# Compressed-branch scores for the prompt: block-diagonal key tile, full-height matmuls and the matching softmax read

A Trainium2 kernel in raw Bass, reviewed for correctness before it was run.

## The reference

~~~python
import math, functools
import jax, jax.numpy as jnp
from jax import lax
import numpy as np
D_MODEL = 1024
BATCH = 1
SEQ = 512
DEPTH = 1
DEC_BATCH = 8
DEC_SEQ = 8
PAST_LEN = 256
PAGE_SIZE = 128
N_HEADS = 8
N_KV = 2
GROUP = N_HEADS // N_KV
HEAD_DIM = 64
ATTN_W = N_HEADS * HEAD_DIM
KV_W = N_KV * HEAD_DIM
CMP_LEN = 32
CMP_STRIDE = 16
SEL_LEN = 64
N_SEL = 8
WINDOW = 512
Q_BLOCK = 128
FORCE_BONUS = 1000.0
CONV_CH = D_MODEL // 2
CONV_WIDTH = 31
D_FF = 2816
FFN_CONV_WIDTH = 3
IN_W = ATTN_W + 6 * KV_W + 3 * N_HEADS + 2 * CONV_CH + 2 * D_MODEL
EPS = 1e-6
NEG = -1e30
TINY = 1e-30
kernel_name = "nsa_conformer_gated_hybrid_step"
def rmsnorm(x, g):
    x32 = x.astype(jnp.float32)
    y = x32 * lax.rsqrt(jnp.mean(x32 * x32, -1, keepdims=True) + EPS) * g.astype(jnp.float32)
    return y.astype(x.dtype)
def layernorm(x, g, b):
    x32 = x.astype(jnp.float32)
    mu = jnp.mean(x32, -1, keepdims=True)
    xc = x32 - mu
    var = jnp.mean(xc * xc, -1, keepdims=True)
    return (xc * lax.rsqrt(var + EPS) * g.astype(jnp.float32) + b.astype(jnp.float32)).astype(x.dtype)
def masked_softmax(s, mask):
    s = jnp.where(mask, s.astype(jnp.float32), NEG)
    m = jnp.max(s, -1, keepdims=True)
    e = jnp.where(mask, jnp.exp(s - m), 0.0)
    return e / jnp.maximum(jnp.sum(e, -1, keepdims=True), TINY)
def causal_dwconv(u_ext, w, b):
    C = u_ext.shape[-1]
    y = lax.conv_general_dilated(u_ext, w[:, None, :], (1,), 'VALID',
                                 dimension_numbers=('NWC', 'WIO', 'NWC'), feature_group_count=C)
    return y + b
def compress_blocks(k, w, b):
    B, T, G, HD = k.shape
    n_cmp = (T - CMP_LEN) // CMP_STRIDE + 1
    idx = (jnp.arange(n_cmp) * CMP_STRIDE)[:, None] + jnp.arange(CMP_LEN)[None, :]
    blk = jnp.transpose(k[:, idx], (0, 1, 3, 2, 4)).reshape(B, n_cmp, G, CMP_LEN * HD)
    return blk @ w + b
def sel_blocks(k):
    B, T, G, HD = k.shape
    n_slc = -(-T // SEL_LEN)
    k = jnp.pad(k, ((0, 0), (0, n_slc * SEL_LEN - T), (0, 0), (0, 0)))
    return jnp.transpose(k.reshape(B, n_slc, SEL_LEN, G, HD), (0, 3, 1, 2, 4))
def cmp_to_sel_map(n_cmp, n_slc):
    s = jnp.arange(n_cmp) * CMP_STRIDE
    e = s + CMP_LEN - 1
    js = jnp.arange(n_slc) * SEL_LEN
    je = js + SEL_LEN - 1
    return ((s[:, None] <= je[None, :]) & (e[:, None] >= js[None, :])).astype(jnp.float32)
def nsa_core(q, t, gates, kcmp, vcmp, cmp_end, sel_map, ks_blk, vs_blk, kw, vw, kw_pos):
    B, Tq = q.shape[:2]
    q = q * (HEAD_DIM ** -0.5)
    s_c = jnp.einsum('bqgrd,bngd->bqgrn', q, kcmp)
    p_c = masked_softmax(s_c, (cmp_end[None, :] <= t[:, None])[None, :, None, None, :])
    o_c = jnp.einsum('bqgrn,bngd->bqgrd', p_c.astype(vcmp.dtype), vcmp)
    imp = jnp.einsum('bqgrn,nj->bqgj', p_c, sel_map)
    n_slc = sel_map.shape[1]
    jb = jnp.arange(n_slc)
    cur = (t // SEL_LEN)[:, None]
    valid = (jb[None, :] * SEL_LEN) <= t[:, None]
    forced = (jb[None, :] == 0) | (jb[None, :] == cur) | (jb[None, :] == cur - 1)
    score = jnp.where(valid[None, :, None, :],
                      imp + FORCE_BONUS * forced[None, :, None, :].astype(jnp.float32), -1.0)
    n_top = min(N_SEL, n_slc)
    _, sel = lax.top_k(score, n_top)
    bi = jnp.arange(B)[:, None, None, None]
    gi = jnp.arange(N_KV)[None, None, :, None]
    k_s = ks_blk[bi, gi, sel]
    v_s = vs_blk[bi, gi, sel]
    kpos = sel[..., None] * SEL_LEN + jnp.arange(SEL_LEN)
    mask_s = (kpos <= t[None, :, None, None, None]).reshape(B, Tq, N_KV, 1, n_top * SEL_LEN)
    s_s = jnp.einsum('bqgrd,bqgnkd->bqgrnk', q, k_s).reshape(B, Tq, N_KV, GROUP, n_top * SEL_LEN)
    p_s = masked_softmax(s_s, mask_s).reshape(B, Tq, N_KV, GROUP, n_top, SEL_LEN)
    o_s = jnp.einsum('bqgrnk,bqgnkd->bqgrd', p_s.astype(v_s.dtype), v_s)
    dt = t[:, None] - kw_pos[None, :]
    mask_w = ((dt >= 0) & (dt <= WINDOW) & (kw_pos >= 0)[None, :])[None, :, None, None, :]
    s_w = jnp.einsum('bqgrd,bkgd->bqgrk', q, kw)
    p_w = masked_softmax(s_w, mask_w)
    o_w = jnp.einsum('bqgrk,bkgd->bqgrd', p_w.astype(vw.dtype), vw)
    return (gates[:, :, 0][..., None] * o_c + gates[:, :, 1][..., None] * o_s
            + gates[:, :, 2][..., None] * o_w)
def nsa_prompt(q, gates, kc, vc, ks, vs, kw, vw, phi):
    w_pk, b_pk, w_pv, b_pv = phi
    B, S = q.shape[:2]
    kcmp = compress_blocks(kc, w_pk, b_pk)
    vcmp = compress_blocks(vc, w_pv, b_pv)
    n_cmp = kcmp.shape[1]
    cmp_end = jnp.arange(n_cmp) * CMP_STRIDE + (CMP_LEN - 1)
    ks_blk = sel_blocks(ks)
    vs_blk = sel_blocks(vs)
    sel_map = cmp_to_sel_map(n_cmp, ks_blk.shape[2])
    kw_pad = jnp.pad(kw, ((0, 0), (WINDOW, 0), (0, 0), (0, 0)))
    vw_pad = jnp.pad(vw, ((0, 0), (WINDOW, 0), (0, 0), (0, 0)))
    nb = S // Q_BLOCK
    qb = q.reshape(B, nb, Q_BLOCK, N_KV, GROUP, HEAD_DIM).swapaxes(0, 1)
    gb = gates.reshape(B, nb, Q_BLOCK, 3, N_KV, GROUP).swapaxes(0, 1)
    def one_block(args):
        q_i, g_i, i = args
        start = i * Q_BLOCK
        t = start + jnp.arange(Q_BLOCK)
        kw_i = lax.dynamic_slice_in_dim(kw_pad, start, WINDOW + Q_BLOCK, axis=1)
        vw_i = lax.dynamic_slice_in_dim(vw_pad, start, WINDOW + Q_BLOCK, axis=1)
        kw_pos = start - WINDOW + jnp.arange(WINDOW + Q_BLOCK)
        return nsa_core(q_i, t, g_i, kcmp, vcmp, cmp_end, sel_map, ks_blk, vs_blk, kw_i, vw_i, kw_pos)
    o = lax.map(one_block, (qb, gb, jnp.arange(nb)))
    o = o.swapaxes(0, 1).reshape(B, S, ATTN_W)
    win = jnp.stack([kw, vw], 2)[:, -WINDOW:]
    return o, win
def nsa_sample(q, gates, kc, vc, ks, vs, kw, vw, phi, past, win_buf):
    w_pk, b_pk, w_pv, b_pv = phi
    P = past.shape[1]
    WB = win_buf.shape[1]
    Tq = q.shape[1]
    kc_all = jnp.concatenate([past[:, :, 0], kc], 1)
    vc_all = jnp.concatenate([past[:, :, 1], vc], 1)
    ks_all = jnp.concatenate([past[:, :, 2], ks], 1)
    vs_all = jnp.concatenate([past[:, :, 3], vs], 1)
    kcmp = compress_blocks(kc_all, w_pk, b_pk)
    vcmp = compress_blocks(vc_all, w_pv, b_pv)
    n_cmp = kcmp.shape[1]
    cmp_end = jnp.arange(n_cmp) * CMP_STRIDE + (CMP_LEN - 1)
    ks_blk = sel_blocks(ks_all)
    vs_blk = sel_blocks(vs_all)
    sel_map = cmp_to_sel_map(n_cmp, ks_blk.shape[2])
    new_w = jnp.stack([kw, vw], 2)
    win_all = jnp.concatenate([win_buf, new_w], 1)
    kw_pos = P - WB + jnp.arange(WB + Tq)
    t = P + jnp.arange(Tq)
    o = nsa_core(q, t, gates, kcmp, vcmp, cmp_end, sel_map, ks_blk, vs_blk,
                 win_all[:, :, 0], win_all[:, :, 1], kw_pos)
    return o.reshape(q.shape[0], Tq, ATTN_W), win_all[:, -WINDOW:]
def mixer_inputs(z, w_in):
    B, T = z.shape[:2]
    sizes = [ATTN_W] + [KV_W] * 6 + [3 * N_HEADS, 2 * CONV_CH]
    cuts = [int(c) for c in np.cumsum(sizes)]
    pieces = jnp.split(z @ w_in, cuts, axis=-1)
    q = pieces[0].reshape(B, T, N_KV, GROUP, HEAD_DIM)
    kc, vc, ks, vs, kw, vw = [p.reshape(B, T, N_KV, HEAD_DIM) for p in pieces[1:7]]
    g_nsa = jax.nn.sigmoid(pieces[7]).reshape(B, T, 3, N_KV, GROUP)
    u2 = pieces[8]
    u = u2[..., :CONV_CH] * jax.nn.sigmoid(u2[..., CONV_CH:])
    g_mrg = jax.nn.sigmoid(pieces[9]).reshape(B, T, 2, D_MODEL)
    return q, kc, vc, ks, vs, kw, vw, g_nsa, u, g_mrg
def conformer_conv(u, hist, conv_w, conv_b, ln_g, ln_b):
    ext = jnp.concatenate([hist, u], 1)
    y = jax.nn.silu(layernorm(causal_dwconv(ext, conv_w, conv_b), ln_g, ln_b))
    return y, ext[:, -(CONV_WIDTH - 1):]
def conv_ffn(z, hist, w_up, cw, cb, w_down):
    ext = jnp.concatenate([hist, z @ w_up], 1)
    h = causal_dwconv(ext, cw, cb)
    g, v = jnp.split(h, 2, axis=-1)
    return (jax.nn.gelu(g, approximate=True) * v) @ w_down, ext[:, -(FFN_CONV_WIDTH - 1):]
def trunk_layer(x, attend, conv_hist, ffn_hist, g_mix_pre, g_mix_post, g_ffn_pre, g_ffn_post, w_in,
                w_attn_out, conv_w, conv_b, conv_ln_g, conv_ln_b, w_conv_out, w_out, w_up,
                ffn_conv_w, ffn_conv_b, w_down):
    z = rmsnorm(x, g_mix_pre)
    q, kc, vc, ks, vs, kw, vw, g_nsa, u, g_mrg = mixer_inputs(z, w_in)
    o_attn, win_state = attend(q, g_nsa, kc, vc, ks, vs, kw, vw)
    o_conv, conv_state = conformer_conv(u, conv_hist, conv_w, conv_b, conv_ln_g, conv_ln_b)
    h = (g_mrg[:, :, 0] * (o_attn @ w_attn_out) + g_mrg[:, :, 1] * (o_conv @ w_conv_out)) @ w_out
    x = x + rmsnorm(h, g_mix_post)
    f, ffn_state = conv_ffn(rmsnorm(x, g_ffn_pre), ffn_hist, w_up, ffn_conv_w, ffn_conv_b, w_down)
    x = x + rmsnorm(f, g_ffn_post)
    kv_rows = jnp.stack([kc, vc, ks, vs], 2)
    return x, kv_rows, win_state, conv_state, ffn_state
def setup_inputs(seed: int = 0) -> dict:
    key = jax.random.key(seed)
    ks = list(jax.random.split(key, 32))
    f32 = jnp.float32
    def nrm(k, shape, scale):
        return jax.random.normal(k, shape, f32) * scale
    n_pages = PAST_LEN // PAGE_SIZE
    n_used = DEC_BATCH * n_pages
    n_phys = n_used + max(1, n_used // 4)
    win_buf = min(WINDOW, PAST_LEN)
    page_table = jax.random.permutation(ks[0], n_phys)[:n_used].reshape(DEC_BATCH, n_pages).astype(jnp.int32)
    return {
        "x_prompt": nrm(ks[1], (BATCH, SEQ, D_MODEL), 1.0),
        "x_sample": nrm(ks[2], (DEC_BATCH, DEC_SEQ, D_MODEL), 1.0),
        "cache_kv": nrm(ks[3], (DEPTH, n_phys, PAGE_SIZE, 4, N_KV, HEAD_DIM), 1.0),
        "state_kv_win": nrm(ks[4], (DEPTH, DEC_BATCH, win_buf, 2, N_KV, HEAD_DIM), 1.0),
        "state_conv": nrm(ks[5], (DEPTH, DEC_BATCH, CONV_WIDTH - 1, CONV_CH), 0.5),
        "state_ffn": nrm(ks[6], (DEPTH, DEC_BATCH, FFN_CONV_WIDTH - 1, 2 * D_FF), 1.0),
        "page_table": page_table,
        "norm_mix_pre": 1.0 + nrm(ks[7], (DEPTH, D_MODEL), 0.05),
        "norm_mix_post": 1.0 + nrm(ks[8], (DEPTH, D_MODEL), 0.05),
        "norm_ffn_pre": 1.0 + nrm(ks[9], (DEPTH, D_MODEL), 0.05),
        "norm_ffn_post": 1.0 + nrm(ks[10], (DEPTH, D_MODEL), 0.05),
        "w_in": nrm(ks[11], (DEPTH, D_MODEL, IN_W), D_MODEL ** -0.5),
        "w_phi_k": nrm(ks[12], (DEPTH, CMP_LEN * HEAD_DIM, HEAD_DIM), (CMP_LEN * HEAD_DIM) ** -0.5),
        "b_phi_k": nrm(ks[13], (DEPTH, HEAD_DIM), 0.02),
        "w_phi_v": nrm(ks[14], (DEPTH, CMP_LEN * HEAD_DIM, HEAD_DIM), (CMP_LEN * HEAD_DIM) ** -0.5),
        "b_phi_v": nrm(ks[15], (DEPTH, HEAD_DIM), 0.02),
        "w_attn_out": nrm(ks[16], (DEPTH, ATTN_W, D_MODEL), ATTN_W ** -0.5),
        "conv_w": nrm(ks[17], (DEPTH, CONV_WIDTH, CONV_CH), CONV_WIDTH ** -0.5),
        "conv_b": nrm(ks[18], (DEPTH, CONV_CH), 0.02),
        "conv_ln_g": 1.0 + nrm(ks[19], (DEPTH, CONV_CH), 0.05),
        "conv_ln_b": nrm(ks[20], (DEPTH, CONV_CH), 0.02),
        "w_conv_out": nrm(ks[21], (DEPTH, CONV_CH, D_MODEL), CONV_CH ** -0.5),
        "w_out": nrm(ks[22], (DEPTH, D_MODEL, D_MODEL), D_MODEL ** -0.5),
        "w_up": nrm(ks[23], (DEPTH, D_MODEL, 2 * D_FF), D_MODEL ** -0.5),
        "ffn_conv_w": nrm(ks[24], (DEPTH, FFN_CONV_WIDTH, 2 * D_FF), FFN_CONV_WIDTH ** -0.5),
        "ffn_conv_b": nrm(ks[25], (DEPTH, 2 * D_FF), 0.02),
        "w_down": nrm(ks[26], (DEPTH, D_FF, D_MODEL), D_FF ** -0.5),
    }
def reference(x_prompt, x_sample, cache_kv, state_kv_win, state_conv, state_ffn, page_table,
              norm_mix_pre, norm_mix_post, norm_ffn_pre, norm_ffn_post, w_in,
              w_phi_k, b_phi_k, w_phi_v, b_phi_v, w_attn_out, conv_w, conv_b, conv_ln_g, conv_ln_b,
              w_conv_out, w_out, w_up, ffn_conv_w, ffn_conv_b, w_down):
    B = x_prompt.shape[0]
    DB = x_sample.shape[0]
    xp, xs = x_prompt, x_sample
    kv_p, kv_s, win_p, win_s, conv_p, conv_s, ffn_p, ffn_s = [], [], [], [], [], [], [], []
    for l in range(DEPTH):
        lw = (norm_mix_pre[l], norm_mix_post[l], norm_ffn_pre[l], norm_ffn_post[l], w_in[l],
              w_attn_out[l], conv_w[l], conv_b[l], conv_ln_g[l], conv_ln_b[l], w_conv_out[l], w_out[l],
              w_up[l], ffn_conv_w[l], ffn_conv_b[l], w_down[l])
        phi = (w_phi_k[l], b_phi_k[l], w_phi_v[l], b_phi_v[l])
        attend_p = functools.partial(nsa_prompt, phi=phi)
        conv_h0 = jnp.zeros((B, CONV_WIDTH - 1, CONV_CH), xp.dtype)
        ffn_h0 = jnp.zeros((B, FFN_CONV_WIDTH - 1, 2 * D_FF), xp.dtype)
        xp, r_kv, r_win, r_conv, r_ffn = trunk_layer(xp, attend_p, conv_h0, ffn_h0, *lw)
        kv_p.append(r_kv); win_p.append(r_win); conv_p.append(r_conv); ffn_p.append(r_ffn)
        past = cache_kv[l][page_table].reshape(DB, -1, 4, N_KV, HEAD_DIM)
        attend_s = functools.partial(nsa_sample, phi=phi, past=past, win_buf=state_kv_win[l])
        xs, r_kv, r_win, r_conv, r_ffn = trunk_layer(xs, attend_s, state_conv[l], state_ffn[l], *lw)
        kv_s.append(r_kv); win_s.append(r_win); conv_s.append(r_conv); ffn_s.append(r_ffn)
    return (xp, xs, jnp.stack(kv_p), jnp.stack(kv_s), jnp.stack(win_p), jnp.stack(win_s),
            jnp.stack(conv_p), jnp.stack(conv_s), jnp.stack(ffn_p), jnp.stack(ffn_s))
_drawn_inputs = setup_inputs
def setup_inputs(seed=0):
    import zlib
    import numpy as np
    out = dict(_drawn_inputs(seed))
    spreads = {}
    factors = {'b_phi_k': 8.0, 'b_phi_v': 4.341, 'conv_ln_b': 3.728, 'ffn_conv_b': 3.388}
    for name, (base, spread) in spreads.items():
        noise = np.random.default_rng([zlib.crc32(name.encode()), seed]).standard_normal(out[name].shape)
        drawn = base * np.exp(spread * noise) if base else spread * noise
        out[name] = __import__('jax').numpy.asarray(drawn.astype(out[name].dtype))
    for name, factor in factors.items():
        out[name] = (out[name] * factor).astype(out[name].dtype)
    return out
~~~

## The kernel before

This version passed the check below.

Parts that the change does not touch are left out, as marked.

~~~python
from contextlib import ExitStack
import concourse.bass as bass
from concourse import mybir
F32 = mybir.dt.float32
F32R = mybir.dt.float32r
BF16 = mybir.dt.bfloat16
I32 = mybir.dt.int32
ALU = mybir.AluOpType
ACT = mybir.ActivationFunctionType
AX = mybir.AxisListType
P = 128
D = 1024
KT = D // P
SEQ = 512
DB, DT = 8, 8
NS = DB * DT
NT = SEQ + NS
TT = 5
HALF = NT // 2
PAST = 256
PAGE = 128
NPG = DB * PAST // PAGE
HEADS, KVH, G, HD = 8, 2, 4, 64
CL, CS = 32, 16
NCP = (SEQ - CL) // CS + 1
NCS = (PAST + DT - CL) // CS + 1
CC_T = SEQ + DB * PAST
NCALL = (CC_T - CL) // CS + 1
CH = 512
CT = CH // P
CW = 31
HIST = CW - 1
SB_S = HIST + DT
EXT = HIST + SEQ + DB * SB_S
FF = 2816
FT = FF // P
FW = 3
UEXT = 2 + SEQ + DB * (2 + DT)
CEXT = UEXT - 2
EPS = 1e-6
NEG = -1e30
TINY = 1e-30
OFF_KV = 512
OFF_GATE = OFF_KV + 6 * 128
OFF_GLU = OFF_GATE + 24
OFF_MRG = OFF_GLU + 2 * CH
IN_W = OFF_MRG + 2 * D
ROWS = [P] * 4 + [NS]
P_FW = 0
P_CW = P_FW + FW * 2 * FT
P_FB = P_CW + CW * CT
P_CB = P_FB + 2 * FT
P_GPRE = P_CB + CT
P_GFFN = P_GPRE + KT
P_LNG = P_GFFN + KT
P_LNB = P_LNG + CT
P_ALL = P_LNB + CT
S_GLU = 0
S_KV = S_GLU + 2 * CT
S_Q = S_KV + 6
S_GATE = S_Q + 4
S_G1 = S_GATE + 1
S_G0 = S_G1 + KT
S_MRG = S_G0 + KT
S_OUT = S_MRG + KT
S_UP = S_OUT + KT
S_DOWN = S_UP + 2 * FT
S_END = S_DOWN + FT
KV_SLOT = (2, 3, 0, 4, 1, 5)
S_CMP_K = S_KV + 1
S_CST = S_KV + 5
S_CMP_V = S_Q + 1
S_TOK = S_Q
S_GTOK = S_G1 + 1
S_GSEL = S_G1 + 3
S_VC = S_G1 + 5
LN_MEAN, LN_XC, LN_SQ, LN_VAR, LN_TAKE = (13, 29), (14, 30), (15, 31), (45, 47), (46, 48)
SEQ_GROUPS = [(0, 3), (3, 3), (6, 2)]
AHEAD = 1
# ... lines 80 to 87 left out
UNITS = [(4 + hf, 0, g, c) for hf in range(2) for c in (0, 1, 2) for g in range(KVH)]
UNITS += [(i, r, g, c) for i in (3, 2, 1, 0) for r in range(G) for c in (1, 2) for g in range(KVH)]
NU = len(UNITS)
NPAIR = NU // 2
LAST = [max(n for n, u in enumerate(UNITS) if u[0] == q) for q in range(6)]
LN_ADD = (4, 6, 8, 36, 38, 40)
LN_ROOT, LN_NORM, LN_SWISH = NU, NU, NU + 6
FIRST = [min(n for n, u in enumerate(UNITS) if u[0] == q) for q in range(6)]
# ... lines 96 to 107 left out
TAPS = tap_plan()
def place(q):
    return 5 - q if q < 4 else q - 4
FILL = [(2, 2)] * 6 + [(1, 1)] * 16 + [(2, 1), (2, 1), (2, 0)] * 2 + [(2, 2)] * 10 + [(4, 4), (2, 2), (2, 2)]
# ... lines 112 to 114 left out
FILL_END = [min(p for p in range(len(FILL)) if fill_at(p, 1)[1] >= 8 * (j + 1)) for j in range(2 * KT)]
# ... lines 116 to 120 left out
def build_layer(nc, x_prompt, x_sample, cache_kv, state_kv_win, state_conv, state_ffn, page_table,
# ... lines 122 to 127 left out
    with ctx:
# ... lines 129 to 131 left out
        A = 0
        B = A + 2 * KT * NT
        C = B + 6 * 1024
        DD = C + 4 * NT
        E = DD + 6 * NT
        FV = E + TT * 768
        GK = FV + NPG * P
        H = GK + 2 * DB * PAST
        I = H + NPG * P
        J = I + 4096 + 2 * CC_T + 2 * 768
        K = J + CT * EXT + CT * NT + 8
# ... lines 143 to 212 left out
        junk3 = at("junk3", [P, D], F32, C + 2 * FT * NT + D)
        used = [K]
        def small(name, shape, dt=F32):
            cols = 1
            for d in shape[1:]:
                cols *= d
            if dt == BF16:
                cols = (cols + 1) // 2
            t = at(name, shape, dt, used[0])
            used[0] += (cols + 7) // 8 * 8
            return t
        ident = small("ident", [P, P])
# ... lines 225 to 230 left out
        rsel = small("rsel", [P, G])
        cneg = small("cneg", [P, 4, NCP])
        c01 = small("c01", [P, 4, NCP])
        mean_w = small("mean_w", [P, P])
        par = small("par", [P, P_ALL])
        bphi = small("bphi", [P, 2])
        ss = small("ss", [P, TT])
        ssh = small("ssh", [P, 2, TT])
        rstd = small("rstd", [P, TT])
        nmax = small("nmax", [P, NU])
        esum = small("esum", [P, NU])
        rinv = small("rinv", [P, NU])
        gtok = small("gtok", [P, TT, 24])
        gsel4 = small("gsel4", [P, 2, 6, G])
        gsel = small("gsel", [P, 2, 6])
        kcmp = small("kcmp", [P, NCP + DB * NCS])
        vcmpT = small("vcmpT", [P, NCP + DB * NCS])
        vcp = small("vcp", [NCP, P])
        vcs = small("vcs", [DB * NCS, P])
        qs = small("qs", [P, 2, P])
        cmax = small("cmax", [P, HEADS])
        csum = small("csum", [P, HEADS])
        cgate = small("cgate", [P, HEADS])
        ptab = small("ptab", [1, NPG], I32)
        pT3 = at("pT3", [P, 512], F32, used[0])
        sfT = small("sfT", [P, 2 * FT, 2 * DB])
        pT_at = [pT[:, 0, :], pT[:, 1, :], pT[:, 2, :], pT3[:, :]]
        assert base + 4 * used[0] <= nc.sbuf_usable_end, (base + 4 * used[0], nc.sbuf_usable_end)
        ps = ctx.enter_context(nc.psum_tensor("ps", [P, 8, 512], F32))
        pf = ps[:, :, :].rearrange("p b n -> p (b n)")
        LO = 512 - HALF
        def pair(q, a=0, b=NT, m=P):
            return pf[0:m, 1024 * q + LO + a:1024 * q + LO + b]
        def sem(name):
            return ctx.enter_context(nc.semaphore(name))
        raw_in = [sem("raw_in0"), sem("raw_in1")]
        hi_done = sem("hi_done")
        lo_done = sem("lo_done")
        slot_used = sem("slot_used")
        par_in = sem("par_in")
        scv_in = sem("scv_in")
        x_in = [sem(f"x_in{i}") for i in range(TT)]
        ptab_in = sem("ptab_in")
        bphi_in = sem("bphi_in")
        page_in = [sem("page_in0"), sem("page_in1")]
        phi_in = sem("phi_in")
        pool_init = sem("pool_init")
        const_ok = sem("const_ok")
        par_t = sem("par_t")
        par_ok = sem("par_ok")
# ... lines 281 to 298 left out
        conv_prod = sem("conv_prod")
        kv_ok = sem("kv_ok")
        cc_ok = sem("cc_ok")
        q_ok = sem("q_ok")
        gt_ok = sem("gt_ok")
        mid_t = sem("mid_t")
        gtok_ok = sem("gtok_ok")
        g1_ok = sem("g1_ok")
        g0_full = sem("g0_full")
        g0_ev = sem("g0_ev")
        ktok_t = sem("ktok_t")
        ktok_ok = sem("ktok_ok")
        cst_t = sem("cst_t")
        cst_ok = sem("cst_ok")
        cst_out = sem("cst_out")
        kv_out = sem("kv_out")
        win_out = sem("win_out")
        cmp_mm = sem("cmp_mm")
        cmp_part = sem("cmp_part")
        cmp_sum = sem("cmp_sum")
        cmp_ok = sem("cmp_ok")
        vc_t = sem("vc_t")
        vc_ok = sem("vc_ok")
        rsel_ok = sem("rsel_ok")
        gsel_mm = sem("gsel_mm")
        gsel_ok = sem("gsel_ok")
        qs_ok = sem("qs_ok")
        s_full = sem("s_full")
        nmax_ok = sem("nmax_ok")
        exp_ok = sem("exp_ok")
        rinv_ok = sem("rinv_ok")
        scaled = sem("scaled")
        pt_full = sem("pt_full")
        pt_part = sem("pt_part")
        pt_ok = sem("pt_ok")
        pt_odd = sem("pt_odd")
        pt_half = sem("pt_half")
        pv_done = sem("pv_done")
        cs_half = sem("cs_half")
        cs_full = sem("cs_full")
        cs_step = sem("cs_step")
        ce_in = sem("ce_in")
        ce_ok = sem("ce_ok")
        pc_ok = sem("pc_ok")
        pct_full = sem("pct_full")
        pct_ok = sem("pct_ok")
        oh_ok = sem("oh_ok")
        ol_ok = sem("ol_ok")
        ln_mean = sem("ln_mean")
        ln_sum = sem("ln_sum")
        ln_xc = sem("ln_xc")
        ln_sq = sem("ln_sq")
        ln_var = sem("ln_var")
        ln_step = sem("ln_step")
        ln_rs = sem("ln_rs")
        ln_xn = sem("ln_xn")
        silu_ok = sem("silu_ok")
        c_step = sem("c_step")
        m_attn = sem("m_attn")
        m_sig = sem("m_sig")
# ... lines 359 to 510 left out
        def _(pool):
            pool.sem_inc(h_mul, AHEAD)
            pool.dma_start(ptab[:, :], page_table.rearrange("b j -> (b j)").unsqueeze(0)).then_inc(ptab_in, 16)
            init = [0]
            def fill(t, v):
                pool.wait_ge(pool_init, init[0])
                nc.gpsimd.memset(t, v).then_inc(pool_init, 1)
                init[0] += 1
            def select(t, op, fillv, b0, pattern, cm):
                pool.wait_ge(pool_init, init[0])
                nc.gpsimd.affine_select(out=t, in_=t, compare_op=op, fill=fillv, base=b0, pattern=pattern,
                                        channel_multiplier=cm).then_inc(pool_init, 1)
                init[0] += 1
            fill(ident[:, :], 0.0)
            select(ident[:, :], ALU.not_equal, 1.0, 0, [[-1, P]], 1)
            pool.wait_ge(pool_init, init[0])
            nc.gpsimd.tensor_copy(identb[:, :], ident[:, :]).then_inc(const_ok, 1)
            pool.wait_ge(ptab_in, 16)
            def load_page(n):
# ... lines 530 to 537 left out
            load_page(1)
            fill(causal[:, :], 0.0)
            select(causal[:, :], ALU.is_ge, NEG, 0, [[-1, P]], 1)
            fill(rowsel[:, :, :], 1.0)
            for g in range(KVH):
                select(rowsel[g * HD:(g + 1) * HD, :, :].rearrange("k h p -> k (h p)"), ALU.is_equal, 0.0, 0,
                       [[-DT, DB], [0, G], [-1, DT]], 1)
            fill(newmask[:, :], 0.0)
            for g in range(KVH):
                rows = slice(g * HD, (g + 1) * HD)
                select(newmask[rows, :], ALU.is_ge, NEG, 0, [[-1, NS]], 1)
                select(newmask[rows, :], ALU.is_ge, NEG, DT - 1, [[DT, DB], [0, DT]], -1)
            fill(cmpmask[:, :], 0.0)
            for g in range(KVH):
                rows = slice(g * HD, (g + 1) * HD)
                select(cmpmask[rows, :], ALU.is_ge, NEG, 0, [[-DT, DB], [0, NCS]], 1)
                select(cmpmask[rows, :], ALU.is_ge, NEG, DT - 1, [[DT, DB], [0, NCS]], -1)
            fill(rselT[:, :], 1.0)
            select(rselT[:, :], ALU.is_equal, 0.0, 0, [[0, 4], [-1, G], [0, DT]], 1)
            fill(cneg[:, :, :], 0.0)
            select(cneg[:, :, :], ALU.is_ge, NEG, 1 - CL, [[P, 4], [-CS, NCP]], 1)
            fill(c01[:, :, :], 1.0)
            select(c01[:, :, :], ALU.is_ge, 0.0, 1 - CL, [[P, 4], [-CS, NCP]], 1)
            pool.wait_ge(pool_init, init[0])
            nc.gpsimd.memset(mean_w[:, :], 1.0 / CH).then_inc(const_ok, 1)
            for j, w in enumerate((w_phi_k, w_phi_v)):
                v = w[0].rearrange("(f t h) e -> h f t e", f=2, h=HD)
                for g in range(KVH):
                    for f in range(2):
                        pool.dma_start(phi[g * HD:(g + 1) * HD, j, :, f ^ g, :], v[:, f]).then_inc(phi_in, 16)
            for g in range(KVH):
                for q, b in enumerate((b_phi_k, b_phi_v)):
                    pool.dma_start(bphi[g * HD:(g + 1) * HD, q:q + 1], b[0].unsqueeze(1)).then_inc(bphi_in, 16)
            for n in range(NPG):
                pool.wait_ge(page_in[n % 2], 32 * (n // 2 + 1))
                nc.gpsimd.tensor_copy(vsel[:, n, :], page[:, n % 2, 384:512]).then_inc(vcopy, 1)
                nc.gpsimd.tensor_copy(vwin[:, n, :], page[:, n % 2, 640:768]).then_inc(vcopy, 1)
                if n + 2 < NPG:
                    load_page(n + 2)
            pool.dma_start(wins_v[:, 0:PAST, :], state_kv_win[0].rearrange("b t a g h -> b t (a g h)"))\
                .then_inc(win_out, 16)
            for j in range(2):
                pool.wait_ge(kv_ok, j + 1)
                nc.gpsimd.tensor_copy(cc[:, j, :, 0:SEQ // CS],
                                      kvT[:, KV_SLOT[j], 0:SEQ].rearrange("p (a s) -> p s a", s=CS)).then_inc(cc_ok, 1)
            for l in range(1, CW):
                pool.wait_ge(conv_prod, 2 * (l + 1))
                if l > 1:
                    pool.wait_ge(conv_3, l - 1)
                nc.gpsimd.tensor_tensor(yc[:, CT - 1, :], yc[:, CT - 1, :], cprod[:, l % 3, :], ALU.add)\
                    .then_inc(conv_3, 1)
            pool.wait_ge(gsel_ok, 1)
            for n, (q, r, g, c) in enumerate(UNITS):
                pool.wait_ge(rinv_ok, n + 1)
                gate = gtok[:, q, c * HEADS + g * G + r:c * HEADS + g * G + r + 1] if q < 4 \
                    else gsel[:, q - 4, c * KVH + g:c * KVH + g + 1]
                w = probs_at[n % 4][:, 0:width(n)]
                nc.gpsimd.tensor_scalar(w, w, rinv[:, n:n + 1], gate, ALU.mult, ALU.mult).then_inc(scaled, 1)
                if n in LN_ADD:
# ... lines 597 to 607 left out
                    nc.gpsimd.tensor_tensor(lnv[:, :], src[:, 0, :] if j % 3 == 0 else lnv[:, :], src[:, j % 3 + 1, :],
                                            ALU.add).then_inc(ln_sum, 1)
            pool.wait_ge(c_step, 2 * CT)
            pool.wait_ge(m_attn, 1)
# ... lines 612 to 646 left out
        def _(act):
# ... lines 648 to 658 left out
            def hi(s):
# ... lines 660 to 662 left out
                n = KT * 24 if s == S_GATE else 1024
                nc.scalar.copy(wh[:, s % 2, 0:n], raw[:, s % 2, 0:n]).then_inc(hi_done, 1)
            for t in range(TT + 1):
                if t < TT:
# ... lines 667 to 676 left out
                    .then_inc(scv_in, 16)
            hi(0)
            hi(1)
            act.wait_ge(par_ok, 2)
            act.wait_ge(sq_done, TT)
            for k in range(KT):
                act.wait_ge(z_full, k + 1)
                nc.scalar.activation(zh[:, k, :], pf[:, 1024 * (k % 4):1024 * (k % 4) + NT], ACT.Copy,
                                     scale=par[:, P_GPRE + k:P_GPRE + k + 1]).then_inc(zhi_ok, 1)
            def cmp_bias(j):
                dst = (kcmp, vcmpT)[j]
                act.wait_ge(cmp_sum, 2 * (j + 1))
                for g in range(KVH):
                    rows = slice(g * HD, (g + 1) * HD)
                    nc.scalar.activation(dst[rows, 0:NCP], ps[rows, 4 + g, 0:NCP], ACT.Identity,
                                         bias=bphi[rows, j:j + 1]).then_inc(cmp_ok, 1)
                    c0, nb = SEQ // CS, PAST // CS
                    nc.scalar.activation(
                        dst[rows, NCP:].rearrange("p (b n) -> p b n", n=NCS),
                        ps[rows, 4 + g, c0:c0 + DB * nb].rearrange("p (b n) -> p b n", b=DB)[:, :, 0:NCS],
                        ACT.Identity, bias=bphi[rows, j:j + 1]).then_inc(cmp_ok, 1)
            def cmp_halves(j):
                act.wait_ge(cmp_mm, 2 * (j + 1))
                if j == 0:
                    act.wait_ge(vcopy, 2 * NPG)
                else:
                    act.wait_ge(cst_out, 16 * (1 + DB))
                for g in range(KVH):
                    nc.scalar.copy(ctmp[:, g, :], ps[:, 4 + g, 0:CC_T // CS]).then_inc(cmp_part, 1)
            def state_rows_out():
                act.wait_ge(vcopy, 2 * NPG)
                act.wait_ge(cst_t, 1)
                nc.scalar.copy(cst[96:96 + HIST, 2, :], ps[0:HIST, 5, :]).then_inc(cst_ok, 1)
                for q, (_, nb) in enumerate(SEQ_GROUPS):
                    act.wait_ge(cst_t, q + 2)
                    nc.scalar.copy(cst[0:nb * SB_S, q, :], ps[0:nb * SB_S, (6, 7, 4)[q], :]).then_inc(cst_ok, 1)
                act.wait_ge(cst_ok, 4)
                act.dma_start(conv_prompt[0, 0], cst[96:96 + HIST, 2, :]).then_inc(cst_out, 16)
                for b in range(DB):
                    r0 = (b % 3) * SB_S + DT
                    act.dma_start(conv_sample[0, b], cst[r0:r0 + HIST, b // 3, :]).then_inc(cst_out, 16)
            def kv_rows(i):
                act.wait_ge(ktok_t, i + 1)
                b0 = 6 * 512
                nc.scalar.copy(ktok[0:ROWS[i], i, :], pf[0:ROWS[i], b0:b0 + 768]).then_inc(ktok_ok, 1)
            def kv_rows_out(i):
                act.wait_ge(ktok_ok, i + 1)
# ... lines 724 to 742 left out
            def cmp_exp(i):
                act.wait_ge(ce_in, i + 1)
                if i >= 1:
                    act.wait_ge(pc_ok, i)
                nc.scalar.activation(se[:, :, :], sc[:, :, :], ACT.Exp).then_inc(ce_ok, 1)
            def past(n):
                act.wait_ge(past_t, n + 1)
# ... lines 750 to 757 left out
            for s in range(S_G0):
# ... lines 759 to 767 left out
                elif s < S_Q:
                    nc.scalar.copy(kvT[:, KV_SLOT[s - S_KV], :], pair(e % 2)).then_inc(kv_ok, 1)
                elif s < S_GATE:
                    nc.scalar.mul(qT[:, s - S_Q, :], pair(e % 2), HD ** -0.5).then_inc(q_ok, 1)
                elif s == S_GATE:
                    act.wait_ge(ktok_t, TT)
# ... lines 774 to 797 left out
                if s == S_GATE:
                    act.wait_ge(q_ok, G)
                    nc.scalar.copy(qs[:, :, :].rearrange("p h (b r t) -> p (h b) r t", r=G, t=DT),
                                   qT[:, :, SEQ:NT].rearrange("p r (b t) -> p b r t", t=DT)).then_inc(qs_ok, 1)
                if s == S_GTOK:
                    act.wait_ge(mid_t, 1)
                    nc.scalar.copy(gtok[:, 0:4, :], ps[:, 5, 0:96].rearrange("p (i c) -> p i c", c=24))\
                        .then_inc(gtok_ok, 1)
                    nc.scalar.copy(gtok[0:NS, 4, :], ps[0:NS, 5, 96:120]).then_inc(gtok_ok, 1)
                if s == S_VC:
                    act.wait_ge(vc_t, 1)
                    nc.scalar.copy(vcp[:, :], ps[0:NCP, 6, 256:256 + P]).then_inc(vc_ok, 1)
                    nc.scalar.copy(vcs[:, :], ps[0:DB * NCS, 6, 384:384 + P]).then_inc(vc_ok, 1)
            def gate_out(j):
                t = j // 2
# ... lines 813 to 820 left out
                else:
                    act.wait_ge(pv_done, LAST[5] + 1)
                nc.scalar.copy(g0_at[t][:, (j % 2) * HALF:(j % 2 + 1) * HALF], ps[:, 3, 0:HALF]).then_inc(g0_ev, 1)
            act.wait_ge(cst_out, 16 * (1 + DB))
            act.wait_ge(conv_3, CW - 1)
            for n in range(NU + 7):
# ... lines 827 to 833 left out
                if 0 <= m < NU and m % 2:
# ... lines 835 to 838 left out
                    if q < 4:
                        nc.scalar.copy(pT_at[m % 4][:, 0:width(m)], ps[:, 4 + m % 2, 0:width(m)]).then_inc(pt_odd, 1)
                    elif c == 0:
                        nc.scalar.copy(pT_at[m % 4][0:DB * NCS, 0:P], ps[0:DB * NCS, 4 + m % 2, 0:P])\
                            .then_inc(pt_odd, 1)
                    else:
                        nc.scalar.copy(pT_at[m % 4][:, 0:PAST], ps[:, 4 + m % 2, 0:PAST]).then_inc(pt_half, 1)
                        nc.scalar.copy(pT_at[m % 4][0:NS, PAST:PAST + P], ps[0:NS, 4 + m % 2, PAST:PAST + P])\
                            .then_inc(pt_odd, 1)
# ... lines 848 to 901 left out
            for st in range(2, 8):
                s = S_OUT + st
                act.wait_ge(raw_in[s % 2], raw_value(s))
                act.wait_ge(slot_used, S_MRG)
                nc.scalar.copy(out_w(st)[0], raw[:, s % 2, :]).then_inc(hi_done, 1)
            def square(i, half, s_end, junk_i, done):
                if half == 1:
# ... lines 909 to 931 left out
            def z2_high(n):
# ... lines 933 to 938 left out
                if n == 3:
                    act.wait_ge(z2_ok, 3)
                nc.scalar.copy(high, src).then_inc(z2_hi, 1)
            for t in range(6):
                if t < 3:
# ... lines 944 to 966 left out
            with act.Fori(0, FT) as i:
                for j in range(2):
                    b = (S_UP + j) % 2
                    act.wait_ge(raw_in[b], 16 * i + raw_value(S_UP + j + 2))
                    act.wait_ge(slot_used, 2 * i + (S_UP + j + 1))
                    nc.scalar.copy(wh[:, b, :], raw[:, b, :]).then_inc(hi_done, 1)
                    act.wait_ge(cv_step, 6 * i + AHEAD)
                    nc.scalar.copy(u[:, j, 2:2 + SEQ], pair(j, 0, SEQ)).then_inc(u_ev[j], 1)
                    nc.scalar.copy(u[:, j, 2 + SEQ:UEXT].rearrange("p (b t) -> p b t", t=DT + 2)[:, :, 2:DT + 2],
                                   pair(j, SEQ, NT).rearrange("p (b t) -> p b t", t=DT)).then_inc(u_ev[j], 1)
                act.wait_ge(cv_step, 6 * i + 3 + AHEAD)
                nc.scalar.activation(cv[:, 0, :], cv[:, 0, :], ACT.Gelu_apprx_tanh).then_inc(act_ok, 1)
            for kc in range(FT // 2):
                hi(S_DOWN + kc + 2)
                for q in range(2 * kc, min(2 * kc + 2, 11)):
                    act.wait_ge(ul_t, q + 1)
                    nc.scalar.copy(ustage[:, q * 512:(q + 1) * 512], ps[0:18, 5 + q % 3, :]).then_inc(ul_ev, 1)
            act.wait_ge(ffn_out, 32)
            act.wait_ge(gp2_in, 16)
# ... lines 986 to 1001 left out
        def _(dve):
# ... lines 1003 to 1040 left out
            def conv_taps(done, tiles, l0, l1):
                for l in range(l0, l1):
                    for part in range(2):
                        for n, c in enumerate(tiles):
                            w, src, dst = tap(c, l, part)
                            if l == 0:
                                if part == 0 and n == 0:
                                    dve.wait_ge(hist_ok, 2 * CT)
                                    dve.wait_ge(ext0, 1)
                                    dve.wait_ge(glu_p, tiles[-1] + 1)
                                    dve.wait_ge(glu_ok, tiles[-1] + 1)
                                nc.vector.tensor_scalar(dst, src, w, par[:, P_CB + c:P_CB + c + 1], ALU.mult,
                                                        ALU.add).then_inc(done, 1)
                            else:
                                dve.wait_ge(done, (2 * (l - 1) + part) * len(tiles) + n + 1)
                                nc.vector.scalar_tensor_tensor(dst, src, w, dst, ALU.mult, ALU.add)\
                                    .then_inc(done, 1)
            cstep = [0]
            def link(ins):
                cstep[0] += 1
                ins.then_inc(cs_step, 1)
                dve.wait_ge(cs_step, cstep[0])
            def cmp_soft(i):
                dve.wait_ge(cs_full, i + 1)
                link(nc.vector.tensor_tensor(
                    sc[:, :, :], ps[:, 7, 0:HEADS * 32].rearrange("p (h n) -> p h n", n=32)[:, :, 0:NCP],
                    cneg[:, 3 - i, :].unsqueeze(1).broadcast_to([P, HEADS, NCP]), ALU.add))
                link(nc.vector.tensor_reduce(cmax[:, :], sc[:, :, :], AX.X, ALU.max))
                nc.vector.tensor_tensor(sc[:, :, :], sc[:, :, :],
                                        cmax[:, :].unsqueeze(2).broadcast_to([P, HEADS, NCP]),
                                        ALU.subtract).then_inc(ce_in, 1)
            def cmp_norm(i):
                dve.wait_ge(ce_ok, i + 1)
                if i >= 1:
                    dve.wait_ge(pct_full, 2 * i)
                link(nc.vector.tensor_tensor(se[:, :, :], se[:, :, :],
                                             c01[:, 3 - i, :].unsqueeze(1).broadcast_to([P, HEADS, NCP]), ALU.mult))
                link(nc.vector.tensor_reduce(csum[:, :], se[:, :, :], AX.X, ALU.add))
                link(nc.vector.tensor_scalar(csum[:, :], csum[:, :], TINY, None, ALU.max))
                link(nc.vector.reciprocal(csum[:, :], csum[:, :]))
                link(nc.vector.tensor_tensor(cgate[:, :], csum[:, :], gtok[:, 3 - i, 0:HEADS], ALU.mult))
                nc.vector.tensor_tensor(sm[:, :, :], se[:, :, :],
                                        cgate[:, :].unsqueeze(2).broadcast_to([P, HEADS, NCP]),
                                        ALU.mult).then_inc(pc_ok, 1)
            def cmp_turn(i, hf):
                dve.wait_ge(pct_full, 2 * i + hf + 1)
                if i >= 2:
                    dve.wait_ge(pv_done, LAST[3 - (i - 2)] + 1)
                nc.vector.tensor_copy(pcT[:, i % 2, 4 * hf:4 * hf + 4, :].rearrange("p h t -> p (h t)"),
                                      ps[0:NCP, 7, :]).then_inc(pct_ok, 1)
            for s in range(S_G0):
                if s < S_G0 - 1:
# ... lines 1093 to 1108 left out
                if s == S_GSEL:
# ... lines 1110 to 1112 left out
                    for hf in range(2):
                        nc.vector.tensor_tensor(
                            gsel4[:, hf], ps[:, 5, 128 + 32 * hf:128 + 32 * hf + 24].rearrange("p (c r) -> p c r", r=G),
                            rsel[:, :].unsqueeze(1).broadcast_to([P, 6, G]), ALU.mult).then_inc(rsel_ok, 1)
                    dve.wait_ge(rsel_ok, 3)
                    nc.vector.tensor_reduce(gsel[:, :, :].rearrange("p h c -> p (h c)"),
# ... lines 1119 to 1236 left out
            def mean_square(i, sq, pre, step):
# ... lines 1238 to 1240 left out
                nc.vector.scalar_tensor_tensor(ss[0:m, i:i + 1], ssh[0:m, 1, i:i + 1], 1.0 / D, ssh[0:m, 0, i:i + 1],
                                               ALU.mult, ALU.add).then_inc(step, 1)
                dve.wait_ge(step, 2 * i + 1)
                nc.vector.reciprocal(ss[0:m, i:i + 1], ss[0:m, i:i + 1]).then_inc(step, 1)
            def add_normed(i, src, rs, ev, ok):
# ... lines 1246 to 1248 left out
                nc.vector.scalar_tensor_tensor(x1[0:m, i, :], src[0:m, i, :], rstd[0:m, i:i + 1], x1[0:m, i, :],
                                               ALU.mult, ALU.add).then_inc(ok, 1)
            def scaled_out(i):
                dve.wait_ge(o_sq, i + 1)
# ... lines 1253 to 1258 left out
            def add_out(i):
# ... lines 1260 to 1262 left out
                nc.vector.scalar_tensor_tensor(x1[0:m, i, :], hb[0:m, i, :], rstd[0:m, i:i + 1], x1[0:m, i, :],
                                               ALU.mult, ALU.add).then_inc(x1_ok, 1)
            def mean_x1(i):
                dve.wait_ge(sq3, i + 1)
# ... lines 1267 to 1312 left out
            with dve.Fori(0, FT) as i:
                for j in range(2):
# ... lines 1315 to 1333 left out
                    nc.vector.tensor_scalar(cv[:, j, :], u[:, j, 0:CEXT], par[:, bass.ds(t + P_FW, 1)],
                                            par[:, bass.ds(t + P_FB, 1)], ALU.mult, ALU.add).then_inc(cv_step, 1)
                    for l in (1, 2):
                        dve.wait_ge(cv_step, 6 * i + 3 * j + l + AHEAD)
                        nc.vector.scalar_tensor_tensor(cv[:, j, :], u[:, j, l:l + CEXT],
                                                       par[:, bass.ds(t + P_FW + l * 2 * FT, 1)],
                                                       cv[:, j, :], ALU.mult, ALU.add).then_inc(cv_step, 1)
                dve.wait_ge(h_mul, 2 * i + 2 + AHEAD)
                nc.vector.tensor_scalar(hh[:, bass.ds(i, 1), :], hs[:, :].unsqueeze(1), 1.0, None, ALU.mult)\
# ... lines 1343 to 1362 left out
        def _(pe):
# ... lines 1364 to 1368 left out
            def tile(q, slot, k0, kn, src, m=P, view=None, halves=(0, 1)):
# ... lines 1370 to 1381 left out
                return last
            pe.wait_ge(const_ok, 1)
            pe.wait_ge(par_in, 16 * 9)
            nc.tensor.transpose(ps[:, 6, 0:P], par_raw[:, 0, :], ident[:, :])
# ... lines 1386 to 1419 left out
            def compress(j):
# ... lines 1421 to 1426 left out
                for t in range(CS):
                    for g in range(KVH):
                        rows = slice(g * HD, (g + 1) * HD)
                        mm = nc.tensor.matmul(ps[:, 4 + g, 0:CC_T // CS],
                                              phi[rows, j, t, :, :].rearrange("p f e -> p (f e)"),
# ... lines 1432 to 1434 left out
            def cmp_join(j):
                pe.wait_ge(cmp_part, 2 * (j + 1))
                for g in range(KVH):
                    for f in range(2):
                        h = f ^ g
                        mm = nc.tensor.matmul(ps[g * HD:(g + 1) * HD, 4 + g, 0:NCALL], ident[:, h * HD:(h + 1) * HD],
                                              ctmp[:, g, f:f + NCALL], start=(f == 0), stop=(f == 1))
                    mm.then_inc(cmp_sum, 1)
            def state_rows():
                pe.wait_ge(cmp_ok, 4)
                for c in range(CT):
                    mm = nc.tensor.transpose(ps[0:HIST, 5, c * P:(c + 1) * P], ext[:, c, SEQ:SEQ + HIST], ident[:, :])
                mm.then_inc(cst_t, 1)
                for q, (b0, nb) in enumerate(SEQ_GROUPS):
                    if q == 2:
                        pe.wait_ge(cmp_ok, 4)
                    for c in range(CT):
                        c0 = HIST + SEQ + b0 * SB_S
                        mm = nc.tensor.transpose(ps[0:nb * SB_S, (6, 7, 4)[q], c * P:(c + 1) * P],
                                                 ext[:, c, c0:c0 + nb * SB_S], ident[:, :])
                    mm.then_inc(cst_t, 1)
            def kv_rows(i):
                if i == 0:
                    pe.wait_ge(kv_ok, 6)
                    pe.wait_ge(cst_ok, 4)
                else:
                    pe.wait_ge(ktok_ok, i)
                for j in range(6):
                    c0 = 6 * 512 + j * P
                    mm = nc.tensor.transpose(pf[0:ROWS[i], c0:c0 + P], kvT[:, KV_SLOT[j], i * P:i * P + ROWS[i]], ident[:, :])
                mm.then_inc(ktok_t, 1)
            def cmp_scores(i):
                q0 = (3 - i) * P
                if i == 0:
                    pe.wait_ge(cmp_ok, 8)
                else:
                    pe.wait_ge(pct_ok, 2 * i)
                if i in (1, 2):
                    pe.wait_ge(ln_xc, CT * i)
                if i == 3:
                    pe.wait_ge(ln_step, 2)
                for h in range(HEADS):
                    g, r = h // G, h % G
                    if h == G:
                        pe.wait_ge(cs_half, i + 1)
                    mm = nc.tensor.matmul(ps[:, 7, h * 32:h * 32 + NCP], qT[g * HD:(g + 1) * HD, r, q0:q0 + P],
                                          kcmp[g * HD:(g + 1) * HD, 0:NCP], start=True, stop=True)
                    if h == G - 1:
                        mm.then_inc(cs_half, 1)
                mm.then_inc(cs_full, 1)
            z = (zh, zl)
            for s in range(S_G0):
                pe.wait_ge(lo_done, s + 1)
                if s >= 2:
                    t = s - 2
                    if t < S_KV and t % 2 == 0:
                        pe.wait_ge(sg_ok, t // 2 + 1)
                    elif t < S_KV:
                        pe.wait_ge(glu_p, t // 2 + 1)
                        pe.wait_ge(glu_ok, t // 2 + 1)
                    elif t < S_Q:
                        pe.wait_ge(kv_ok, t - S_KV + 1)
                    elif t < S_GATE:
                        pe.wait_ge(q_ok, t - S_Q + 1)
                    elif t == S_GATE:
                        pe.wait_ge(gt_ok, 1)
                    else:
                        pe.wait_ge(g1_ok, t - S_G1 + 1)
                if s == S_GATE:
                    vh = wh[:, s % 2, 0:KT * 24].rearrange("p (k n) -> p k n", n=24)
# ... lines 1505 to 1523 left out
                if s == S_GTOK:
                    pe.wait_ge(cmp_ok, 8)
                    pe.wait_ge(gt_ok, 1)
                    pe.wait_ge(ktok_ok, TT)
# ... lines 1528 to 1531 left out
                if s == S_GSEL:
                    pe.wait_ge(const_ok, 2)
                    pe.wait_ge(gtok_ok, 2)
                    nc.tensor.transpose(ps[:, 5, 256:256 + G], rselT[:, :], ident[0:G, 0:G])
# ... lines 1536 to 1539 left out
                if s == S_VC:
                    pe.wait_ge(cmp_ok, 8)
                    nc.tensor.transpose(ps[0:NCP, 6, 256:256 + P], vcmpT[:, 0:NCP], ident[:, :])
                    nc.tensor.transpose(ps[0:DB * NCS, 6, 384:384 + P], vcmpT[:, NCP:], ident[:, :]).then_inc(vc_t, 1)
            def gate(x0, x1):
                for x in range(x0, x1):
# ... lines 1546 to 1564 left out
            def scores(p):
# ... lines 1566 to 1583 left out
                if c == 0:
                    for rows, bk in heads:
                        nc.tensor.matmul(ps[:, bk, 0:w], qs[rows, hf, :], kcmp[rows, NCP:], start=True, stop=False)
                    for rows, bk in heads:
                        nc.tensor.matmul(ps[:, bk, 0:w], rowsel[rows, hf, :], cmpmask[rows, :], start=False,
                                         stop=True).then_inc(s_full, 1)
                    return
                for b in range(4):
# ... lines 1592 to 1755 left out
            pe.wait_ge(m_mul, 2 * KT - 2)
            def out_mm(i, kc, half, used=False):
                w = [v.rearrange("p (k n) -> p k n", n=512) for v in out_w(2 * kc + half)]
                for kk in range(2):
# ... lines 1760 to 1835 left out
_INS = ["x_prompt", "x_sample", "cache_kv", "state_kv_win", "state_conv", "state_ffn", "page_table",
# ... lines 1837 to 1839 left out
_OUTS = [(1, SEQ, D), (DB, DT, D), (1, 1, SEQ, 4, KVH, HD), (1, DB, DT, 4, KVH, HD), (1, 1, SEQ, 2, KVH, HD),
         (1, DB, PAST + DT, 2, KVH, HD), (1, 1, HIST, CH), (1, DB, HIST, CH), (1, 1, FW - 1, 2 * FF),
         (1, DB, FW - 1, 2 * FF)]
def kernel(**inputs):
# ... lines 1844 to 1849 left out
    for name in _INS:
        a = _np.ascontiguousarray(inputs[name])
        arrays[f"in_{name}_dram"] = a
        args.append(nc.dram_tensor(f"in_{name}_dram", a.shape, _mybir.dt.from_np(a.dtype), kind="ExternalInput").ap())
    for i, shape in enumerate(_OUTS):
        args.append(nc.dram_tensor(f"out_{i}_dram", shape, _mybir.dt.float32, kind="ExternalOutput").ap())
# ... lines 1856 to 1859 left out
~~~

## The change

The compressed-attention scores of a prompt tile used eight half-height matmuls, one per head, with a semaphore between the two KV groups because their row tiles share a PSUM bank. The change stores the compressed keys as a block-diagonal tile `kblk`, zero off the diagonal. One matmul over all 128 partitions then yields both groups for one query head index, so four matmuls replace eight and `cs_half` goes away. `cmp_soft` reads the new column order (r, g, n) and writes `sc` in the old head order, and `kblk` takes spare columns under `sfT`, which belongs to the FFN phase.

~~~diff
--- before.py
+++ after.py
@@ -252,8 +252,9 @@
         csum = small("csum", [P, HEADS])
         cgate = small("cgate", [P, HEADS])
         ptab = small("ptab", [1, NPG], I32)
         pT3 = at("pT3", [P, 512], F32, used[0])
+        kblk = at("kblk", [P, KVH, 32], F32, used[0] + 512)
         sfT = small("sfT", [P, 2 * FT, 2 * DB])
         pT_at = [pT[:, 0, :], pT[:, 1, :], pT[:, 2, :], pT3[:, :]]
         assert base + 4 * used[0] <= nc.sbuf_usable_end, (base + 4 * used[0], nc.sbuf_usable_end)
         ps = ctx.enter_context(nc.psum_tensor("ps", [P, 8, 512], F32))
@@ -316,8 +317,9 @@
         cmp_mm = sem("cmp_mm")
         cmp_part = sem("cmp_part")
         cmp_sum = sem("cmp_sum")
         cmp_ok = sem("cmp_ok")
+        kblk_ok = sem("kblk_ok")
         vc_t = sem("vc_t")
         vc_ok = sem("vc_ok")
         rsel_ok = sem("rsel_ok")
         gsel_mm = sem("gsel_mm")
@@ -333,9 +335,8 @@
         pt_ok = sem("pt_ok")
         pt_odd = sem("pt_odd")
         pt_half = sem("pt_half")
         pv_done = sem("pv_done")
-        cs_half = sem("cs_half")
         cs_full = sem("cs_full")
         cs_step = sem("cs_step")
         ce_in = sem("ce_in")
         ce_ok = sem("ce_ok")
@@ -557,8 +558,9 @@
             fill(cneg[:, :, :], 0.0)
             select(cneg[:, :, :], ALU.is_ge, NEG, 1 - CL, [[P, 4], [-CS, NCP]], 1)
             fill(c01[:, :, :], 1.0)
             select(c01[:, :, :], ALU.is_ge, 0.0, 1 - CL, [[P, 4], [-CS, NCP]], 1)
+            fill(kblk[:, :, :], 0.0)
             pool.wait_ge(pool_init, init[0])
             nc.gpsimd.memset(mean_w[:, :], 1.0 / CH).then_inc(const_ok, 1)
             for j, w in enumerate((w_phi_k, w_phi_v)):
                 v = w[0].rearrange("(f t h) e -> h f t e", f=2, h=HD)
@@ -694,8 +696,14 @@
                     nc.scalar.activation(
                         dst[rows, NCP:].rearrange("p (b n) -> p b n", n=NCS),
                         ps[rows, 4 + g, c0:c0 + DB * nb].rearrange("p (b n) -> p b n", b=DB)[:, :, 0:NCS],
                         ACT.Identity, bias=bphi[rows, j:j + 1]).then_inc(cmp_ok, 1)
+                if j == 0:
+                    act.wait_ge(const_ok, 2)
+                    act.wait_ge(cmp_ok, 4)
+                    for g in range(KVH):
+                        rows = slice(g * HD, (g + 1) * HD)
+                        nc.scalar.copy(kblk[rows, g, 0:NCP], kcmp[rows, 0:NCP]).then_inc(kblk_ok, 1)
             def cmp_halves(j):
                 act.wait_ge(cmp_mm, 2 * (j + 1))
                 if j == 0:
                     act.wait_ge(vcopy, 2 * NPG)
@@ -1062,10 +1070,11 @@
                 dve.wait_ge(cs_step, cstep[0])
             def cmp_soft(i):
                 dve.wait_ge(cs_full, i + 1)
                 link(nc.vector.tensor_tensor(
-                    sc[:, :, :], ps[:, 7, 0:HEADS * 32].rearrange("p (h n) -> p h n", n=32)[:, :, 0:NCP],
-                    cneg[:, 3 - i, :].unsqueeze(1).broadcast_to([P, HEADS, NCP]), ALU.add))
+                    sc[:, :, :].rearrange("p (g r) n -> p g r n", g=KVH),
+                    ps[:, 7, 0:HEADS * 32].rearrange("p (r g n) -> p g r n", r=G, n=32)[:, :, :, 0:NCP],
+                    cneg[:, 3 - i, :].unsqueeze(1).unsqueeze(1).broadcast_to([P, KVH, G, NCP]), ALU.add))
                 link(nc.vector.tensor_reduce(cmax[:, :], sc[:, :, :], AX.X, ALU.max))
                 nc.vector.tensor_tensor(sc[:, :, :], sc[:, :, :],
                                         cmax[:, :].unsqueeze(2).broadcast_to([P, HEADS, NCP]),
                                         ALU.subtract).then_inc(ce_in, 1)
@@ -1472,16 +1481,12 @@
                 if i in (1, 2):
                     pe.wait_ge(ln_xc, CT * i)
                 if i == 3:
                     pe.wait_ge(ln_step, 2)
-                for h in range(HEADS):
-                    g, r = h // G, h % G
-                    if h == G:
-                        pe.wait_ge(cs_half, i + 1)
-                    mm = nc.tensor.matmul(ps[:, 7, h * 32:h * 32 + NCP], qT[g * HD:(g + 1) * HD, r, q0:q0 + P],
-                                          kcmp[g * HD:(g + 1) * HD, 0:NCP], start=True, stop=True)
-                    if h == G - 1:
-                        mm.then_inc(cs_half, 1)
+                pe.wait_ge(kblk_ok, 2)
+                for r in range(G):
+                    mm = nc.tensor.matmul(ps[:, 7, r * 64:(r + 1) * 64], qT[:, r, q0:q0 + P],
+                                          kblk[:, :, :].rearrange("p g n -> p (g n)"), start=True, stop=True)
                 mm.then_inc(cs_full, 1)
             z = (zh, zl)
             for s in range(S_G0):
                 pe.wait_ge(lo_done, s + 1)
~~~

## The check

The check is the build for the chip, then a run in the instruction-level simulator with its race detector on. The run must end, and the outputs must be finite and agree with the reference within bounds. The ways it can end:

A. it passes
B. a data race: two accesses to the same memory (SBUF, PSUM or DRAM) that nothing orders, a PSUM bank conflict among them
C. a semaphore race: a wait that different increments can meet, or an increment or clear that is not ordered with a wait and can change what the wait sees
D. deadlock or hang: instructions wait on each other for ever, whether the build finds the cycle, the simulator stops, or the run times out
E. NaN or inf turns up in an output or on the way
F. wrong values: finite, but they differ from the reference by more than the check allows
G. a read of memory that was never written or still holds another tile's data, or an access out of bounds
H. the build refuses the kernel: no space, an operand or instruction that the hardware rules do not allow, or a check of the builder such as low-precision accumulation
I. the chip stops the program with an error

## The review, before the run

**Placement of `kblk` (least trusted).** `pT3` takes 512 columns at `used[0]`, and `kblk` takes 64 columns at `used[0] + 512`. Then `small("sfT", [P, 2 * FT, 2 * DB])` claims 44·16 = 704 columns from the same start. So `kblk` lies in `sfT` columns 512 to 575, clear of `pT3` and within the asserted space.

It must be dead before `sfT` is written, and that write is not shown. `pT3` already overlays `sfT`, and it serves units with n % 4 == 3. NU is 12 + 64 = 76, so unit 75, the last, uses it. The first 512 columns therefore cannot be filled before the last PV. The last `kblk` read, `cmp_scores(3)`, feeds the output of query tile 0, so it comes earlier on PE than that tile's last PV. Only a separate, earlier fill of the tail of `sfT` would clash, and nothing shown suggests one.

**Initialisation.** `fill(kblk[:, :, :], 0.0)` precedes `pool.wait_ge(pool_init, init[0])` and the `mean_w` memset that raises `const_ok` to 2. ACT waits `const_ok` 2 before writing the diagonal, so memset before copy is ordered. Column 31 of each group stays zero, so no byte PE reads is unwritten.

**Diagonal copies.** In `cmp_bias(0)` ACT makes 2 groups × 2 activations = 4 increments of `cmp_ok`. It then waits `cmp_ok` 4 before reading `kcmp`, which closes the same-engine read after write. Two copies raise `kblk_ok` to 2, and PE waits for 2 on every trip. The semaphore is never cleared and has one producer.

**Deadlock.** `const_ok` 2 comes before the page-copy loop on Pool. `cmp_halves(0)` already waits `vcopy` 2·NPG, which Pool reaches after `const_ok` 2. The added ACT wait is already satisfied by then. `cs_half` is gone from its declaration and its only visible users, and the semaphore total is unchanged.

**Matmul.** `qT[:, r, q0:q0 + P]` holds both groups on 128 partitions, written whole by `nc.scalar.mul(qT[:, s - S_Q, :], pair(e % 2), ...)`. The result at column r·64 + g·32 + n is the sum over group g's 64 rows only. The other rows multiply finite queries by zero. Both operands start at partition 0, with the same fp32 key dtype as before.

**Bank 7.** The scores still use columns 0 to 255. Four groups with `start=True, stop=True` write disjoint columns. As the Trainium skill (PSUM — Partial Sum Buffer) says, a later `first_mm` clears status bits and leaves data alone, and nothing here accumulates across matmuls. All four use the full row height, so the row-tile collision that `cs_half` guarded against no longer arises. Entry is still guarded by `pct_ok`, `ln_xc` and `ln_step`, and exit by `cs_full`, raised by the last matmul. PE completes matmuls in order, so `cs_full` covers all four.

**Softmax read.** The view `"p (r g n) -> p g r n"` has steps g = 32, r = 64, n = 1. The output view of `sc` is `(g r) n`, so head h = g·G + r, as before. Slicing 0:NCP drops the zero column. The mask broadcasts to [128, 2, 4, 31] and depends on neither g nor r. The pattern has three free dimensions, which fits the three 3-D patterns of the tensor-tensor form (Trainium skill, DVE: scalar operands, raw-bit mode, write accounting and state across instructions). One input is in PSUM and one in SBUF, which is allowed.

**Downstream.** `cmp_norm`, `cgate` and `cmp_turn` see `sc` in the old layout. The sample branch still reads `kcmp[rows, NCP:]`, which is untouched. Adding exact zeros leaves the numerics alone.

Chances: A 89%, B 4%, C 1%, D 1%, E 0.5%, F 2%, G 0.5%, H 1.5%, I 0.5%.

Forecast: A.

## The result

The version passed the check. It also gave the right result on a Trainium2 chip.

## An earlier try

An earlier version of this change read memory that it had not written, or went out of bounds:

~~~text
RuntimeError: Attempt to read data for sbuf tensor kblk_156 (id: 113) accessed memory that's potentially conflicting with
  - pT3_155 (line 131, 
~~~

From that version to this one:

~~~diff
--- before.py
+++ after.py
@@ -247,19 +247,19 @@
         vcmpT = small("vcmpT", [P, NCP + DB * NCS])
         vcp = small("vcp", [NCP, P])
         vcs = small("vcs", [DB * NCS, P])
         qs = small("qs", [P, 2, P])
         cmax = small("cmax", [P, HEADS])
         csum = small("csum", [P, HEADS])
         cgate = small("cgate", [P, HEADS])
         ptab = small("ptab", [1, NPG], I32)
         pT3 = at("pT3", [P, 512], F32, used[0])
-        kblk = at("kblk", [P, KVH, 32], F32, used[0])
+        kblk = at("kblk", [P, KVH, 32], F32, used[0] + 512)
         sfT = small("sfT", [P, 2 * FT, 2 * DB])
         pT_at = [pT[:, 0, :], pT[:, 1, :], pT[:, 2, :], pT3[:, :]]
         assert base + 4 * used[0] <= nc.sbuf_usable_end, (base + 4 * used[0], nc.sbuf_usable_end)
         ps = ctx.enter_context(nc.psum_tensor("ps", [P, 8, 512], F32))
         pf = ps[:, :, :].rearrange("p b n -> p (b n)")
         LO = 512 - HALF
         def pair(q, a=0, b=NT, m=P):
             return pf[0:m, 1024 * q + LO + a:1024 * q + LO + b]
         def sem(name):
~~~

## Which parts matter

Each of these was run through the same check:

- the change without its part at lines 698 to 698 (from `def cmp_halves(j):`) of the kernel before: deadlocked ("DeadlockException: Deadlock detected! / simulate(): machine quiescent with 64 timeline(s) still parked — deadlock: /   core 0 I-1617: parked on SemWait { wait: SyncWait { sync_type: semaphore, id: 170, ant_name: Some("nmax_ok"), wait_mode: sem_ge_imm, wait_value: Some(7), wait_reg: None }, receive_overhead_ns: 4 }")

## Why

`kblk` shares memory that is spare at the time, so where it sits decides the most. `pT3` holds 512 columns from `used[0]`, and this version declares `kblk = at("kblk", [P, KVH, 32], F32, used[0] + 512)`. Its 64 columns are 512 to 575 of the 704 that `sfT` then claims, so it is clear of `pT3` and inside the asserted space.

The earlier try put `kblk` at `used[0]`, and the simulator refused a read of it: "Attempt to read data for sbuf tensor kblk_156 (id: 113) accessed memory that's potentially conflicting with - pT3_155". The code shows why. `pT_at[3]` is `pT3`, and unit 3 is odd with q = 4 and c = 1. ACT therefore copies its probabilities to `pT_at[m % 4][:, 0:PAST]`, columns 0 to 255 on all partitions. That covers the whole of the old `kblk`. PE needs `kblk` for four prompt tiles, so a tile written once and read through the phase cannot share bytes with a buffer that is refilled every fourth unit. The two versions differ only in the 512, so that offset decides the outcome.

The second place is the producer of `kblk_ok`. The two copies in `cmp_bias(0)` on ACT raise it to 2, and `pe.wait_ge(kblk_ok, 2)` in `cmp_scores` asks for 2 on every trip. Nothing clears the semaphore, so one production serves all four trips.

In code order the copies stand in `cmp_bias`, right after the key activations. The wait stands in PE's `cmp_scores`, before its matmuls. With the inserted block left out, no instruction raises `kblk_ok`, and that run deadlocked with 64 timelines parked. The line printed is a wait on `nmax_ok` at 7, not on `kblk_ok`. It is best read as an effect further down the chain, but the calls that connect the two are left out above.

The contents of `kblk` are ordered in two steps:
- `fill(kblk[:, :, :], 0.0)` comes before `pool.wait_ge(pool_init, init[0])` and the `mean_w` memset that brings `const_ok` to 2. ACT waits for 2 before it writes the diagonal.
- `act.wait_ge(cmp_ok, 4)` covers the 2 × 2 key activations, so the copies read finished keys.

Without the fill, the off-diagonal blocks and column 31 would never have been written, yet each matmul reads all 64 columns. The `const_ok` wait repeats an order that already holds: `cmp_halves(0)` on ACT waits for `vcopy` at 2·NPG, which Pool raises after that same `pool_init` wait, and `cmp_bias(0)` waits for `cmp_sum`, which follows `cmp_halves(0)`. Neither removal was run.

The numbers hold because group g's columns are nonzero only on group g's 64 rows. The column of a score is r·64 + g·32 + n, and `"p (r g n) -> p g r n"` reads exactly that. The output view `"p (g r) n -> p g r n"` keeps head g·G + r, the order in which `cgate` takes `gtok`. The old order `(h n)` would have mixed the heads; not run.

Dropping `cs_half` is sound because each matmul now spans all 128 partitions, so the two half-height row tiles that it kept apart in bank 7 are gone. `cs_full` hangs on the last matmul and still covers all four. Keeping the half-height matmuls without `cs_half` was not run.

The evidence does not settle how far off the first write of `sfT` columns 512 to 575 lies, since that code is left out. The pass shows only that it did not conflict here. The `const_ok` and `cmp_ok` waits were not removed one at a time.

## On a chip

The chip run gave the right result. The Trainium skill (PSUM — Partial Sum Buffer) reports error 1004, or silently wrong sums for small outputs, when different row tiles of one tiling mode write one bank and quadrant together. The code removes that case here by using the full height of 128 partitions.

## The review in hindsight

The review forecast A, and the version passed. The deciding step was the placement count: "`kblk` lies in `sfT` columns 512 to 575, clear of `pT3`". The earlier try failed at exactly that boundary, so calling this the place of least trust was right.

The count of two increments against a wait for 2 on every trip was the other step that mattered, and the run without the copies confirms that the wait depends on them.

The head-order check also holds: steps g = 32, r = 64, n = 1 against the output view.

The review could not see the writes of `sfT`. It said so and kept 4% on a race rather than treating the matter as closed. It did not spell out why an overlap with `pT3` would break `kblk`. Unit 3's copy into columns 0 to 255 would have shown it.

## What to carry to other kernels

When a new tile is laid over spare memory, list every buffer that shares its bytes and compare lifetimes, not only sizes: a tile read through a whole phase cannot overlap a buffer that the phase keeps refilling. The earlier try failed on this, and an offset past the shared buffer cured it. When a wait on a new semaphore is added, find the instructions that raise it and count them; with the producer left out, the run deadlocked, and the printed wait was on another semaphore.
